# A change to a kernel

A Trainium2 kernel in Tile. Each change is traced through the code before it is run; then its result is given, and at the end why.

## The inputs

From the reference program:

~~~python
D_MODEL = 1024
BATCH = 1
SEQ = 256
DEPTH = 2
CHUNK = 64
Q_BLOCK = 128
MEM_LEN = 256
GMLP_BLOCK = 128
A_GROUPS = 4
A_CH = 128
A_WIDTH = A_GROUPS * A_CH
B_HEADS = 4
B_HEAD_DIM = 128
B_WIDTH = B_HEADS * B_HEAD_DIM
C_HEADS = 4
C_QK_DIM = 64
C_V_DIM = 2 * C_QK_DIM
C_WIDTH = C_HEADS * C_V_DIM
D_GROUPS = 8
D_WIDTH = 512
CONV_W = 3
EVEN_IN = 2 * A_WIDTH + 3 * B_WIDTH + B_HEADS
ODD_IN = 2 * (2 * C_HEADS * C_QK_DIM) + C_WIDTH + 3 * D_WIDTH
EVEN_MIX = A_WIDTH + B_WIDTH
ODD_MIX = C_WIDTH + D_WIDTH
M_HEADS = 4
M_HEAD_DIM = D_MODEL // M_HEADS
D_FF = 2816
N_EXPERTS = 8
TOP_K = 2
D_FF_EXPERT = 3584
REL_BUCKETS = 32
REL_MAX_DIST = 128
EPS = 1e-6
N_EVEN = (DEPTH + 1) // 2
N_ODD = DEPTH // 2
HEAD_DIM = 128
RET_HEADS = D_MODEL // (2 * HEAD_DIM)
RET_DK = HEAD_DIM
RET_DV = HEAD_DIM
HGRN_HEADS = D_MODEL // (2 * HEAD_DIM)
HGRN_DK = HEAD_DIM
HGRN_DV = HEAD_DIM
RET_WIDTH = RET_HEADS * RET_DV
HGRN_WIDTH = HGRN_HEADS * HGRN_DV
RET_QK_W = RET_HEADS * RET_DK
def setup_inputs(seed=0):
    out = dict(first_inputs(seed))
    for name, value in second_inputs(seed + 1).items():
        if name != "x":
            out[name + "_2"] = value
    return out
def setup_inputs(seed=0):
    import zlib
    import numpy as np
    out = dict(_drawn_inputs(seed))
    spreads = {}
    factors = {'norm_mem_q': 3.057,
     'norm_mem_kv': 3.335,
     'diff_lambda_q1': 5.048,
     'ret_norm_w_2': 8.0,
     'hgrn_norm_w_2': 8.0,
     'hgrn_lb_logits_2': 8.0,
     'norm1_w_2': 5.809,
     'norm2_w_2': 6.62,
     'ada_b_2': 3.301,
     'conv_b_2': 34.26,
     'final_norm_w_2': 7.366}
    for name, (base, spread) in spreads.items():
        noise = np.random.default_rng([zlib.crc32(name.encode()), seed]).standard_normal(out[name].shape)
        drawn = base * np.exp(spread * noise) if base else spread * noise
        out[name] = __import__('jax').numpy.asarray(drawn.astype(out[name].dtype))
    for name, factor in factors.items():
        out[name] = (out[name] * factor).astype(out[name].dtype)
    return out
~~~

## The kernel

This version passes the check below. Parts that the changes do not touch are left out, as marked.

~~~python
# ... lines 1 to 5 stand in the diff
F32 = mybir.dt.float32
F32R = mybir.dt.float32r
I32 = mybir.dt.int32
U32 = mybir.dt.uint32
U8 = mybir.dt.uint8
AF = mybir.ActivationFunctionType
ALU = mybir.AluOpType
AX = mybir.AxisListType
PSUM = bass.MemoryType.PSUM
DRAM = bass.MemoryType.DRAM
P, S, D = 128, 256, 1024
EPS = 1e-6
DFF = 2816
DFE = 3584
# ... lines 20 to 26 stand in the diff
    j, i = np.arange(P)[:, None], np.arange(P)[None, :]
    msk = [(j // (2 * m) == i // (2 * m)) & ((j // m) % 2 == 0) & ((i // m) % 2 == 1) for m in (64, 32, 16, 8, 4, 2, 1)]
    return np.ascontiguousarray(np.concatenate(msk + [j == i], 1).astype(np.uint8))
def _constants():
    i = np.arange(P)
    j2 = np.arange(S)
    parts = []
    def put(name, a):
# ... lines 35 to 37 left out
        parts.append(a)
    put("ones", np.ones((P, P)))
    put("ident", np.eye(P))
    put("tri", (i[:, None] <= j2[None, :]))
    put("stri", (i[:, None] < i[None, :]))
    put("cmask", np.where(i[None, :] <= i[:, None], 0.0, NEG))
    put("iota", np.broadcast_to(i[None, :], (P, P)))
    lev = []
    s_, t_ = i[:, None], i[None, :]
    for m in (64, 32, 16, 8, 4, 2, 1):
# ... lines 48 to 50 left out
        lev.append(np.where(right, (s_ > bd) & (s_ <= t_), (s_ > t_) & (s_ <= bd)))
# ... lines 52 to 61 left out
    rb = np.arange(512) - 255
# ... lines 63 to 76 left out
def _layout(inputs):
# ... lines 78 to 83 left out
    rows, off = [], 0
# ... lines 85 to 101 left out
    return {
        "level_masks": _LEVEL_MASKS,
        "vectors": np.ascontiguousarray(np.concatenate(cols, 1)),
        "rows": np.ascontiguousarray(np.concatenate(rows, 1)),
# ... lines 106 to 108 left out
class _Pair:
    def __init__(self, h, l):
        self.h, self.l = h, l
def block_kernel(tc, cst, *args, tap=None):
    nc = tc.nc
    V, A, T, G = nc.vector, nc.scalar, nc.tensor, nc.gpsimd
    out = args[-1]
    w = dict(zip(_ARGS, args))
    es = ExitStack()
    pp = es.enter_context(tc.tile_pool(name="persist", bufs=1))
    sp = es.enter_context(tc.tile_pool(name="small", bufs=2))
    ring = es.enter_context(tc.tile_pool(name="ring", bufs=1))
    ps = es.enter_context(tc.tile_pool(name="psum", bufs=4, space=PSUM))
    _n = [0]
    def nm(s):
        _n[0] += 1
        return f"{s}_{_n[0]}"
    def mmt(shape=(P, 512)):
# ... lines 127 to 140 stand in the diff
        np_ = nk // pieces
        for i_ in range(pieces):
            nc.sync.dma_start(raw[:, i_ * np_:(i_ + 1) * np_, :], ap[r0 + i_ * np_ * P:r0 + (i_ + 1) * np_ * P,
                                                                    c0:c0 + ncol].rearrange("(k p) n -> p k n", p=P))
        return raw
    x = pp.tile([P, 8, S], F32, name="x")
    xin = w["x_t"].rearrange("(k p) t -> p k t", p=P)
    ncore = _COLS["iota"][0] + P
    nvec, nrow = w["vectors"].shape[1], _ROWS["lam"][0] + 256
    cc = pp.tile([P, ncore], F32, name="cc")
    vt_ = pp.tile([P, nvec], F32, name="vectors")
    rw_ = pp.tile([P, nrow], F32, name="rows")
# ... lines 153 to 158 left out
    for kc in range(2):
        ahead[(("even_w_in", 0), kc * 512, 1536)] = load(("even_w_in", 0), kc * 512, 1536, pieces=2 - kc)
    nc.sync.dma_start(rw_, w["rows"][:, 0:nrow])
# ... lines 162 to 164 left out
    def con(name, pool=None, eng=None):
        o, n = _COLS[name]
        if o + n <= ncore:
            return cc[:, o:o + n]
        t = pool.tile([P, n], F32, name="c_" + name, bufs=1)
        (eng or A).dma_start(t, cst[:, o:o + n])
# ... lines 171 to 177 stand in the diff
        h = sp.tile([P, n], F32, tag="rq_h", name=nm("rqh"))
        q = sp.tile([P, n], F32, tag="rq_q", name=nm("rqq"))
        y = sp.tile([P, n], F32, tag="rq_y", name=nm("rqy"))
        b = sp.tile([P, n], I32, tag="rq_b", name=nm("rqb"))
        V.tensor_scalar(m, ss, scale, EPS, op0=ALU.mult, op1=ALU.add)
        V.tensor_scalar(b, m.bitcast(I32), 1, None, op0=ALU.logical_shift_right)
        V.tensor_scalar(y.bitcast(I32), b, -1, 0x5F3759DF, op0=ALU.mult, op1=ALU.add)
        V.tensor_scalar(h, m, -0.5, None, op0=ALU.mult)
        for _ in range(3):
            V.tensor_mul(q, y, y)
            V.tensor_mul(q, q, h)
            V.scalar_tensor_tensor(y, q, 1.5, y, op0=ALU.add, op1=ALU.mult)
        return y
    def rsqrt_cols(ss, scale):
# ... lines 192 to 194 left out
        V.tensor_scalar(m, ss, scale, EPS, op0=ALU.mult, op1=ALU.add)
        V.tensor_scalar(b, m.bitcast(I32), 1, None, op0=ALU.logical_shift_right)
        V.tensor_scalar(h, m, -0.5, None, op0=ALU.mult)
        ys = [sp.tile([P, 1], F32, tag=f"rc_y{t}", name=nm("rcy")) for t in range(2)]
        qs = [sp.tile([P, 1], F32, tag=f"rc_q{t}", name=nm("rcq")) for t in range(2)]
        for t in range(2):
            V.tensor_scalar(ys[t].bitcast(I32), b[:, t:t + 1], -1, 0x5F3759DF, op0=ALU.mult, op1=ALU.add)
        for _ in range(3):
# ... lines 203 to 209 stand in the diff
        h = pool.tile(shape, F32R, tag=tag + "h", name=nm(tag + "h"), bufs=bufs)
        l = pool.tile(shape, F32R, tag=tag + "l", name=nm(tag + "l"), bufs=bufs)
        split_into(h, l, src)
        return _Pair(h, l)
    def split_into(h, l, src):
# ... lines 215 to 231 stand in the diff
        T.matmul(o, sh, ml, start=False, stop=False)
        T.matmul(o, sl, mh, start=False, stop=stop)
    def orders(nf, nk, by_half):
        if by_half:
            return [(f, k + kk) for k in range(0, nk, 2) for f in range(nf) for kk in range(min(2, nk - k))]
        return [(f, k) for f in range(nf) for k in range(nk)]
    def fm_steps(ap, c0, X, ncol=512):
        nf = ncol // P
        banks = [mmt((P, 2, S)) for _ in range((nf + 1) // 2)]
        for kc in range(2):
            ck = chunk(ap, kc * 512, c0, ncol=ncol)
            todo = orders(nf, 4, kc == 0)
            for i, (f, k) in enumerate(todo):
# ... lines 245 to 254 left out
    def tm_steps(ap, c0, X, ncol=512):
        banks = [mmt() for _ in range(2)]
        for kc in range(2):
            ck = chunk(ap, kc * 512, c0, ncol=ncol)
            todo = orders(2, 4, kc == 0)
            for i, (t, k) in enumerate(todo):
                kk = kc * 4 + k
                wh, wl = ck(k)
                sl = slice(t * P, (t + 1) * P)
                mm3(banks[t][:, 0:ncol], X.h[:, kk, sl], X.l[:, kk, sl], wh, wl, kk == 0, kk == 7)
# ... lines 265 to 275 left out
    def proj_fm(*a, **k):
        return run(fm_steps(*a, **k))
    def proj_tm(*a, **k):
        return run(tm_steps(*a, **k))
# ... lines 280 to 286 stand in the diff
            if b == 0:
                self.acc = sq
            elif b < 3:
                V.tensor_add(self.acc, self.acc, sq)
            if b == 2:
                self.st = self.psf()
# ... lines 293 to 298 stand in the diff
            return scale
        def finish(self):
            pass
        def partial(self, sq, first):
            V.tensor_add(sq[:, 0, :], sq[:, 0, :], sq[:, 1, :])
            for t in range(2):
                T.matmul(self.st[:, t:t + 1], sq[:, 0, t * P:(t + 1) * P], ones[:, 0:1],
                         start=(first and t == 0), stop=(not first and t == 1))
        def rms(self):
            return rsqrt_cols(self.st[:, 0:2], 1.0 / D)
        def rstd(self):
            return along_free(self.rms(), self.psf)
    def along_free(r, psf):
        rb = psf()
        for t in range(2):
# ... lines 314 to 323 stand in the diff
            V.tensor_add(xs, xs, acc)
        else:
            for a in range(2):
                k = 2 * b + a
                V.scalar_tensor_tensor(x[:, k, :], acc[:, a, :], gate[:, k:k + 1], x[:, k, :],
                                       op0=ALU.mult, op1=ALU.add)
    def down(key, r0, nk, Y, y0, acc, first, last, gate=None, st=None):
        for c in range(2):
            ck = chunk(key, r0, c * 512, nk=nk)
            for f, k in orders(4, nk, not last):
                b = c * 2 + f // 2
                wh, wl = ck(k)
                mm3(acc[b][:, f % 2, :], wh[:, f * P:(f + 1) * P], wl[:, f * P:(f + 1) * P],
                    Y.h[:, y0 + k, :], Y.l[:, y0 + k, :],
                    first and k == 0 and f % 2 == 0, last and k == nk - 1 and f % 2 == 1)
                if last and k == nk - 1 and f % 2 == 1:
                    add_block(b, acc[b], gate)
                    if b > 0:
                        st.block(b - 1)
        if last:
            st.block(3)
    def outproj(key, Y, order=(0, 1), gate=None):
        acc = [mmt((P, 2, S)) for _ in range(4)]
        st = Stats(x, att)
        for i, kc in enumerate(order):
            down(key, kc * 512, 4, Y, kc * 4, acc, i == 0, i == len(order) - 1, gate, st)
        return st
    def normalise(src, Xt, scale, rb, shift=None):
        for b in range(4):
            tmp = sp.tile([P, 2, S], F32, tag="s512", name=nm("nrm"))
            for a in range(2):
                k = 2 * b + a
                V.scalar_tensor_tensor(tmp[:, a, :], src[:, k, :], scale[:, k:k + 1], rb,
                                       op0=ALU.mult, op1=ALU.mult)
            if shift is None:
                split_into(Xt.h[:, 2 * b:2 * b + 2, :], Xt.l[:, 2 * b:2 * b + 2, :], tmp)
            else:
                for a in range(2):
                    k = 2 * b + a
                    A.activation(Xt.h[:, k, :], tmp[:, a, :], AF.Identity, bias=shift[:, k:k + 1])
                    V.scalar_tensor_tensor(Xt.l[:, k, :], tmp[:, a, :], shift[:, k:k + 1], Xt.h[:, k, :],
                                           op0=ALU.add, op1=ALU.subtract)
        return Xt
    def new_X():
        return _Pair(pp.tile([P, 8, S], F32R, tag="xh", name=nm("xh")),
                     pp.tile([P, 8, S], F32R, tag="xl", name=nm("xl")))
    def ybuf(dt=F32R, shape=(P, 8, S)):
# ... lines 371 to 377 stand in the diff
        scale = st.scaled(scale)
        xu = _Pair(ybuf(F32R, (P, 8, S + 2)), ybuf(F32R, (P, 8, S + 2)))
        if shift is not None:
            A.activation(xu.h[:, :, S], shift, AF.Copy)
            V.tensor_sub(xu.h[:, :, S + 1], shift, xu.h[:, :, S])
        for k in range(8):
# ... lines 384 to 390 stand in the diff
        if shift is not None:
            bc = sp.tile([P, 4], F32, tag="lzb", name=nm("lzb"))
            A.activation(bc, rp[:, 0:4], AF.Copy)
        n = S if shift is None else S + 2
        banks = [fn() for fn in tile_fns]
        for kc in range(2):
            ck = chunk(ap, kc * 512, c0)
            for f, k in orders(4, 4, kc == 0):
                kk = kc * 4 + k
                wh, wl = ck(k)
                fs = slice(f * P, (f + 1) * P)
# ... lines 402 to 404 left out
        for f in range(4):
            if shift is not None:
                V.tensor_reduce(bc[:, f:f + 1], banks[f][:, S:S + 2], AX.X, ALU.add)
            V.tensor_mul(dst[:, f, :], banks[f][:, 0:S], rb)
            post(f, None if bc is None else bc[:, f:f + 1])
        X = normalise(st.src, new_X(), scale, rb, shift)
        st.finish()
        return X
    def ptranspose(srcs, dst):
        pt = att()
        for i, s_ in enumerate(srcs):
            T.transpose(pt[:, i * P:(i + 1) * P], s_, ident)
        return pt
    kvs = {}
    def mem_norm(l, pool, mpool, tag):
        memt = mpool.tile([P, 8, S], F32, tag=tag, name=nm("memt"))
        nc.sync.dma_start(memt, w["mem_t"].rearrange("(k p) t -> p k t", p=P))
        if l == 0:
            kvs["rb"] = pool.tile([P, S], F32, name="memr")
            A.activation(kvs["rb"], stats_of(memt, mmt).rstd(), AF.Copy)
        kvs["M"] = _Pair(pool.tile([P, 8, S], F32R, tag="mh", name=nm("mh")),
                         pool.tile([P, 8, S], F32R, tag="ml", name=nm("ml")))
        normalise(memt, kvs["M"], vec["norm_mem_kv"][:, l * 8:], kvs["rb"])
    def mem_kv(l, pool):
        M = kvs["M"]
# ... lines 430 to 441 left out
    def mem_attention(l, st, fill, after=None):
        fill(3)
        X = norm(st, vec["norm_mem_q"][:, l * 8:])
# ... lines 445 to 447 left out
        with tc.tile_pool(name=nm("ma"), bufs=2) as mp, tc.tile_pool(name=nm("mb"), bufs=1) as mq:
            for hg in range(2):
# ... lines 450 to 453 left out
                for qt in range(2):
# ... lines 455 to 460 left out
                    pr = mp.tile([P, 2, S], F32, tag="pr", name=nm("pr"))
                    softmax(lg, pr, 2)
                    pt = ptranspose([pr[:, h, m * P:(m + 1) * P] for h in range(2) for m in range(2)], None)
# ... lines 464 to 476 left out
    def softmax(lg, pr, nh, bias_fn=None):
# ... lines 478 to 480 left out
        V.tensor_reduce(mx, lg, AX.X, ALU.max, negate=True)
        if bias_fn is not None:
            mx = bias_fn(mx)
        for h in range(nh):
            A.activation(pr[:, h, :], lg[:, h, :], AF.Exp, bias=mx[:, h:h + 1], accum_out=sm[:, h:h + 1])
        V.reciprocal(rs, sm)
        n = pr.shape[-1]
        V.tensor_mul(pr, pr, rs.rearrange("p (h o) -> p h o", o=1).to_broadcast([P, nh, n]))
    def even_mixer(st, kvp):
        wi = ("even_w_in", 0)
        Yp = _Pair(None, None)
        with tc.tile_pool(name="em", bufs=1) as ep:
# ... lines 493 to 495 left out
            X = lazy_proj(st, wi, 1536, vec["norm_mix"], None, k, lambda f, bias: None,
                          (att, att, mmt, mmt))
            for i, b in enumerate(proj_fm(wi, 1024, X)):
                A.activation(q[:, 2 * i:2 * i + 2, :], b, AF.Copy, scale=128.0 ** -0.5)
            mem_norm(0, kvp, kvp, "vt")
            fs = split(row["fw"].rearrange("p (k n) -> p k n", k=8), ep, "fs")
            fb = row["fb"]
            nz = ep.tile([P, 2, 4], F32, name="nz")
            fp = att()
            for t in range(2):
# ... lines 506 to 513 stand in the diff
            A.activation(az, az, AF.Exp, scale=-1.0)
            A.activation(az, az, AF.Ln, bias=1.0)
            V.scalar_tensor_tensor(nls, nz, 0.0, az, op0=ALU.max, op1=ALU.add)
            ncq = ep.tile([P, 2, 4], F32, name="ncq")
            cqp = att()
# ... lines 519 to 522 left out
            for t, b in enumerate(proj_tm(wi, 2048, X)):
                A.activation(vv[:, t, :], b, AF.Copy)
            Yp.h, Yp.l = ybuf(), ybuf()
            for qt in range(2):
# ... lines 527 to 529 left out
                for hp in range(2):
                    lg = att((P, 2, S))
                    for hh in range(2):
# ... lines 533 to 535 left out
                        T.matmul(lg[:, hh, 0:n], nls[:, 0, h:h + 1].to_broadcast([P, P]), tri[:, 0:n], start=False,
                                 stop=(qt == 0 and hh == 1))
                        if qt == 1:
                            T.matmul(lg[:, hh, P:S], nls[:, 1, h:h + 1].to_broadcast([P, P]), tri[:, 0:P], start=False, stop=(hh == 1))
# ... lines 540 to 550 left out
                for m in range(qt + 1):
                    pt = ptranspose([sb[:, h, m * P:(m + 1) * P] for h in range(4)], None)
# ... lines 553 to 558 left out
                qs = slice(qt * P, (qt + 1) * P)
# ... lines 560 to 567 left out
            def gelu2(b, dst):
# ... lines 569 to 572 left out
                A.activation(sq, sq, AF.Tanh, scale=GELU_C)
                V.scalar_tensor_tensor(dst, sq, 1.0, b, op0=ALU.add, op1=ALU.mult)
            v2 = ep.tile([P, 2, 512], F32, name="v2")
            for t, b in enumerate(proj_tm(wi, 512, X)):
# ... lines 577 to 580 left out
                V.tensor_reduce(ss, sq.rearrange("p (g c) -> p g c", g=4), AX.X, ALU.add)
                r = rsqrt(ss, 4, 0.25 / 128.0)
                V.tensor_scalar(r, r, 0.25, None, op0=ALU.mult)
                for g in range(4):
                    gs = slice(g * P, (g + 1) * P)
                    V.scalar_tensor_tensor(v2[:, t, gs], v2[:, t, gs], r[:, g:g + 1], vg[:, gs],
                                           op0=ALU.mult, op1=ALU.mult)
            for t, b in enumerate(proj_tm(wi, 0, X)):
                u2 = ep.tile([P, 512], F32, tag="u2", name=nm("u2"))
                gelu2(b, u2)
                mx = att((P, 4, P))
                for g in range(4):
                    T.matmul(mx[:, g, :], wT[:, g, :], v2[:, t, g * P:(g + 1) * P], start=(g == 0), stop=(g == 3))
                for g in range(4):
                    V.scalar_tensor_tensor(u2[:, g * P:(g + 1) * P], mx[:, g, :], hb[:, g:g + 1],
                                           u2[:, g * P:(g + 1) * P], op0=ALU.add, op1=ALU.mult)
                pt = ptranspose([u2[:, g * P:(g + 1) * P] for g in range(4)], None)
# ... lines 598 to 604 stand in the diff
        nch = (DFF + 511) // 512
        for n in range(nch):
            n0 = n * 512
            nc_ = min(512, DFF - n0)
# ... lines 609 to 618 stand in the diff
                split_into(hid.h[:, 2 * i:2 * i + 2, :], hid.l[:, 2 * i:2 * i + 2, :], hf)
            if pend is not None:
                down(*pend, False)
            pend = (wd, n0, nf, hid, 0, acc, n == 0)
        down(*pend, True, gate, st)
        return st
    def silu2(b, _, fp):
        t = fp.tile([P, 2, S], F32, tag="th", name=nm("th"))
        A.activation(t, b, AF.Tanh, scale=0.5)
        V.scalar_tensor_tensor(t, t, 1.0, b, op0=ALU.add, op1=ALU.mult)
        return t
    def rel_bias_tiles(pool, dpool):
        bucket = con("bucket", pool)
        rb = row["rb"]
        scr = dpool.tile([P * 2048 + 512], F32, name="scr")
        for h in range(4):
            b = att()
            T.matmul(b, rb[:, h:h + 1].to_broadcast([P, P]), bucket, start=True, stop=True)
# ... lines 637 to 655 left out
    def heads_to_features(o, Yp, h0, t, gain):
        pt = ptranspose([o[:, h, :] for h in range(4)], None)
        for h in range(4):
            src = pt[:, h * P:(h + 1) * P]
# ... lines 660 to 662 left out
    def odd_mixer(st, scr, fill):
        wi = ("odd_w_in", 0)
        fill(3)
        X = norm(st, vec["norm_mix"][:, 8:])
        fill(1)
        Yp = _Pair(None, None)
        with tc.tile_pool(name="om", bufs=1) as ep:
# ... lines 670 to 695 left out
            for qt in range(2):
                n = (qt + 1) * P
                o = att((P, 4, P))
                for hp in range(2):
                    hs = slice(hp * 2, hp * 2 + 2)
                    prs, rss = [], []
                    for mp in range(2):
                        pr = ep.tile([P, 2, S], F32, tag=f"pr{mp}", name=nm("pr"))
# ... lines 704 to 725 left out
                    pt = ptranspose([prs[0][:, hh, m * P:(m + 1) * P] for m in range(qt + 1) for hh in range(2)], None)
# ... lines 727 to 742 left out
            for i, b in enumerate(proj_fm(wi, 2048, X)):
                yc = ep.tile([P, 2, S], F32, tag="yc", name=nm("yc"))
                for a in range(2):
                    f = 2 * i + a
                    V.tensor_scalar(yc[:, a, :], hs[:, f, :], cw[:, 8 + f:9 + f], None, op0=ALU.mult)
                    for j in (1, 0):
                        d = 2 - j
                        V.scalar_tensor_tensor(yc[:, a, d:S], hs[:, f, 0:S - d], cw[:, j * 4 + f:j * 4 + f + 1],
                                               yc[:, a, d:S], op0=ALU.mult, op1=ALU.add)
# ... lines 752 to 755 left out
    def moe(st):
        with tc.tile_pool(name="moe", bufs=1) as ep:
            xg = ep.tile([P, 8, S], F32, tag="GT", name="xg")
            scale = vec["norm_ffn"][:, 8:]
            for kk in range(8):
                A.activation(xg[:, kk, :], x[:, kk, :], AF.Copy, scale=scale[:, kk:kk + 1])
            r = st.rms()
            rwt = row["rw"].rearrange("p (k n) -> p k n", k=8)
            lp = att()
            for kk in range(8):
                T.matmul(lp[0:NE, 0:S], rwt[:, kk, :], xg[:, kk, :], start=(kk == 0), stop=(kk == 7))
            lgT = ep.tile([NE, S], F32, name="lgT")
            V.tensor_copy(lgT, lp[0:NE, 0:S])
            lt = att()
            for t in range(2):
                T.transpose(lt[:, t * NE:(t + 1) * NE], lgT[:, t * P:(t + 1) * P], ident[0:NE, 0:NE])
            lg = ep.tile([P, 2, NE], F32, name="lg")
# ... lines 773 to 786 stand in the diff
            for t in range(2):
                V.max(top[:, t, :], lg[:, t, :])
                V.max_index(idx[:, t, :], top[:, t, :], lg[:, t, :])
# ... lines 790 to 805 stand in the diff
            most = ep.tile([P, 1], F32, name="most")
            mosti = ep.tile([P, 1], I32, name="mosti")
            V.tensor_reduce(most, cq[:, 0:NE], AX.X, ALU.max)
# ... lines 809 to 814 stand in the diff
            A.activation(ge[:, :, 1], ge[:, :, 1], AF.Exp)
            V.tensor_scalar(ge[:, :, 0], ge[:, :, 1], 1.0, None, op0=ALU.add)
            V.reciprocal(ge[:, :, 0], ge[:, :, 0])
            V.tensor_mul(ge[:, :, 1], ge[:, :, 1], ge[:, :, 0])
            for t in range(2):
                V.tensor_scalar(C[:, t, :], sel[:, t, 0, :], ge[:, t, 0:1], None, op0=ALU.mult)
                V.scalar_tensor_tensor(C[:, t, :], sel[:, t, 1, :], ge[:, t, 1:2], C[:, t, :],
                                       op0=ALU.mult, op1=ALU.add)
            state = {}
            def places(base):
                state["Gm"] = ep.tile([P, 2, NE, P], F32R, tag="Gm", name=nm("Gm"))
                state["GT"] = ep.tile([P, NE, S], F32R, tag="GT", name=nm("GT"))
                state["gs"] = ep.tile([P, NE], F32, tag="gs", name=nm("gs"))
                state["pos"] = pos
                if base:
                    state["pos"] = ep.tile([P, 2, NE], F32, name="pos2")
                    V.tensor_scalar(state["pos"], pos, float(base), None, op0=ALU.subtract)
            def gather(pr):
                Gm, GT, ps_ = state["Gm"], state["GT"], state["pos"]
                for e in (2 * pr, 2 * pr + 1):
# ... lines 835 to 841 stand in the diff
                    for a in range(2):
                        kk = 2 * kp + a
                        for t in range(2):
                            for i, src in enumerate((xp.h, xp.l)):
                                T.matmul(b[:, a, :], src[:, t, kk * P:(kk + 1) * P],
                                         Gm[:, t, 2 * pr:2 * pr + 2, :],
                                         start=(a == 0 and t == 0 and i == 0), stop=(a == 1 and t == 1 and i == 1))
                    split_into(H.h[:, 2 * kp:2 * kp + 2, :], H.l[:, 2 * kp:2 * kp + 2, :], b)
                pt = ptranspose([Gm[:, t, 2 * pr + i, :].bitcast(F32) for i in range(2) for t in range(2)], None)
                A.activation(GT[:, 2 * pr:2 * pr + 2, :], pt.rearrange("p (i t) -> p i t", i=2), AF.Copy)
                gb = att()
                for i in range(2):
                    e = 2 * pr + i
                    for t in range(2):
                        T.matmul(gb[:, i:i + 1], Gm[:, t, e, :].bitcast(F32), C[:, t, e:e + 1],
                                 start=(i == 0 and t == 0), stop=(i == 1 and t == 1))
                V.tensor_copy(state["gs"][:, 2 * pr:2 * pr + 2], gb[:, 0:2])
                return H
            def expert_proj(ap, c0, H, sl):
                b = mmt()
                for kc in range(2):
                    ck = chunk(ap, kc * 512, c0)
# ... lines 864 to 868 left out
            def expert_down(e, n, hid, acc):
                last = n == DFE // 512 - 1
# ... lines 871 to 875 left out
                if last:
                    yt = ybuf(F32R, (P, 2, D))
                    GT, gs = state["GT"], state["gs"][:, e:e + 1]
                    for c in range(2):
                        cs = slice(c * 512, (c + 1) * 512)
                        A.activation(yt[:, 0, cs], acc[c], AF.Copy, scale=gs)
                        V.scalar_tensor_tensor(yt[:, 1, cs], acc[c], gs, yt[:, 0, cs], op0=ALU.mult, op1=ALU.subtract)
                    for b in range(4):
                        o = mmt((P, 2, S))
                        for a in range(2):
                            ds = slice((2 * b + a) * P, (2 * b + a + 1) * P)
# ... lines 887 to 889 left out
            def round_(base):
                places(base)
                pend = None
                H = gather(0)
                for e in range(NE):
                    acc = [att() for _ in range(2)]
                    sl = slice((e % 2) * P, (e % 2 + 1) * P)
                    He = H
                    for n in range(DFE // 512):
                        gb = expert_proj(("moe_w_gate", 0, e), n * 512, He, sl)
                        th = ep.tile([P, 512], F32, tag="th", name=nm("th"), bufs=2)
                        A.activation(th, gb, AF.Tanh, scale=0.5)
                        V.scalar_tensor_tensor(th, th, 1.0, gb, op0=ALU.add, op1=ALU.mult)
                        ub = expert_proj(("moe_w_up", 0, e), n * 512, He, sl)
                        V.scalar_tensor_tensor(th, th, 0.5, ub, op0=ALU.mult, op1=ALU.mult)
                        pt = ptranspose([th[:, f * P:(f + 1) * P] for f in range(4)], None)
                        hid = split(pt.rearrange("p (f s) -> p f s", f=4), ep, "hid", bufs=2)
                        if pend is not None:
                            expert_down(*pend)
                        pend = (e, n, hid, acc)
                        if e % 2 == 1 and n == 3 and e < NE - 1:
# ... lines 911 to 923 stand in the diff
            acc = sp.tile([P, 512], F32, tag="adaa", name=nm("adaa"), bufs=1)
            for kc in range(2):
                raw = load(("ada_w_2", l), kc * 512, n * 512)
                for k in range(4):
                    kk = kc * 4 + k
                    if kk == 0:
                        V.tensor_scalar(acc, raw[:, k, :], cact[:, kk:kk + 1], None, op0=ALU.mult)
                    else:
                        V.scalar_tensor_tensor(acc, raw[:, k, :], cact[:, kk:kk + 1], acc, op0=ALU.mult, op1=ALU.add)
# ... lines 933 to 935 left out
            for f in range(4):
                T.matmul(cb[:, f:f + 1], acc[:, f * P:(f + 1) * P], ones[:, 0:1], start=(f == 0), stop=(f == 3))
            V.tensor_add(cols[:, n * 4:n * 4 + 4], cb[:, 0:4], vec["ada_b_2"][:, l * 48 + n * 4:l * 48 + n * 4 + 4])
            yield
    def modulation(cols, nvec, base):
        sc = sp.tile([P, 8], F32, tag="modsc", name=nm("modsc"))
        V.scalar_tensor_tensor(sc, cols[:, base + 8:base + 16], 1.0, nvec[:, 0:8], op0=ALU.add, op1=ALU.mult)
        return sc, cols[:, base:base + 8]
    def hybrid_mixer(l, st, cols, lb, omlb, levr, lmask, cpool):
        wi = ("w_in_2", l)
        sc, sh = modulation(cols, vec["norm1_w_2"][:, l * 8:], 0)
        Yp = _Pair(None, None)
        with tc.tile_pool(name="hm", bufs=1) as ep:
# ... lines 949 to 969 left out
            for t in range(2):
                pt = ptranspose([lft[:, h, t * P:(t + 1) * P] for h in range(4)], None)
# ... lines 972 to 1036 left out
            for c0, scale in ((0, 1.0), (512, 128.0 ** -0.5)):
                dst = ep.tile([P, 4, S], F32, name=nm("rot"), tag="hk" if c0 else "hq")
                for i, b in enumerate(proj_fm(wi, c0, X)):
# ... lines 1040 to 1045 left out
                    cs = rc.rearrange("p (o n) -> p o n", o=1).to_broadcast([P, 2, S])
# ... lines 1047 to 1085 left out
    def conv_silu2(l):
        cw, cb = vec["conv_w_2"][:, l * 66:], vec["conv_b_2"][:, l * 22:]
        def act(b, f0, fp):
            nf = 2
            a = fp.tile([P, 2, S], F32, tag="ca", name=nm("ca"))
            for i in range(nf):
                f = f0 + i
                V.tensor_scalar(a[:, i, :], b[:, i, :], cw[:, 44 + f:45 + f], cb[:, f:f + 1], op0=ALU.mult, op1=ALU.add)
                for j in (1, 0):
                    d = 2 - j
                    V.scalar_tensor_tensor(a[:, i, d:S], b[:, i, 0:S - d], cw[:, j * 22 + f:j * 22 + f + 1],
                                           a[:, i, d:S], op0=ALU.mult, op1=ALU.add)
            t = fp.tile([P, 2, S], F32, tag="th", name=nm("th"))
            A.activation(t, a, AF.Tanh, scale=0.5)
            V.scalar_tensor_tensor(t, t, 1.0, a, op0=ALU.add, op1=ALU.mult)
            return t
        return act
    def filler(gens):
        gens = list(gens)
        def fill(n):
            while n > 0 and gens:
# ... lines 1107 to 1109 left out
                except StopIteration:
                    gens.pop(0)
        return fill
    adac = [pp.tile([P, 48], F32, name=f"adac{l}") for l in range(2)]
    cact = pp.tile([P, 8], F32, name="cact")
    A.activation(cact, vec["c_2"][:, 0:8], AF.Tanh, scale=0.5)
# ... lines 1116 to 1122 stand in the diff
        if tap: tap("mix0", x)
        st = mem_attention(0, st, filler([mem_kv(0, kvp)]), lambda pool: mem_norm(1, kvp, pool, "memt"))
        if tap: tap("mem0", x)
        fill = filler([mem_kv(1, kvp)])
        with tc.tile_pool(name="ff0", bufs=2) as fp:
            fill(3)
            X = norm(st, vec["norm_ffn"])
            scr = rel_bias_tiles(fp, dpool)
            fill(1)
            st = ffn(X, ("ffn_w_gate", 0), ("ffn_w_up", 0), ("ffn_w_down", 0), silu2, fp)
        if tap: tap("ffn0", x)
        st = odd_mixer(st, scr, fill)
        if tap: tap("mix1", x)
        st = mem_attention(1, st, fill)
        if tap: tap("mem1", x)
    side[0](999)
    side[0] = None
    moe(st)
    if tap: tap("ffn1", x)
    def final_norm(st, name, after):
        rb = st.rstd()
        for b in range(4):
            for k in (2 * b, 2 * b + 1):
                V.scalar_tensor_tensor(x[:, k, :], x[:, k, :], vec[name][:, k:k + 1], rb, op0=ALU.mult, op1=ALU.mult)
            after(b)
    class ChainedStats(Stats):
        def __init__(self, g, pool):
            self.g, self.src, self.psf = g, x, mmt
# ... lines 1151 to 1156 stand in the diff
                A.activation(sq, x[:, 2 * b:2 * b + 2, :], AF.Square)
                for a in range(2):
                    for t in range(2):
                        T.matmul(self.st[:, 2 * t:2 * t + 2], sq[:, a, t * P:(t + 1) * P], g2[:, 2 * b + a, :],
                                 start=(b + a + t == 0), stop=(b == 3 and a == 1 and t == 1))
        def close(self):
# ... lines 1163 to 1167 left out
            r2 = rsqrt_cols(m, 1.0 / D)
            rr = [sp.tile([P, 1], F32, tag=f"cs_r{t}", name=nm("csr")) for t in range(2)]
            for t in range(2):
                V.tensor_mul(rr[t], r[t], r2[t])
            rb = along_free(rr, mmt)
            self.rb = along_free(r, mmt)
            return rb
        def rstd(self):
            return self.close()
        def scaled(self, scale):
            sc = sp.tile([P, 8], F32, tag="cs_s", name=nm("css"))
            V.tensor_mul(sc, scale[:, 0:8], self.g[:, 0:8])
# ... lines 1180 to 1183 left out
    with tc.tile_pool(name="b2", bufs=1) as bp:
        st = ChainedStats(vec["norm_final"], bp)
# ... lines 1186 to 1201 left out
        V.tensor_scalar(omlb, lb, -1.0, 1.0, op0=ALU.mult, op1=ALU.add)
# ... lines 1203 to 1208 left out
        for l in range(2):
            st = hybrid_mixer(l, st, adac[l], lb, omlb, levr, lmask, cpool)
            if tap: tap(f"hyb{l}", x)
            with tc.tile_pool(name=nm("cf"), bufs=2) as fp:
                sc, sh = modulation(adac[l], vec["norm2_w_2"][:, l * 8:], 24)
                zt = fp.tile([P, 4, S], F32, name=nm("zt"), bufs=1)
                X = lazy_proj(st, ("w_gate_2", l), 0, sc, sh, zt,
# ... lines 1216 to 1222 stand in the diff
    es.close()
_LARGE = ['even_w_in', 'even_w_out', 'odd_w_in', 'odd_w_out', 'mem_w_q', 'mem_w_kv', 'mem_w_o', 'ffn_w_gate',
          'ffn_w_up', 'ffn_w_down', 'moe_w_gate', 'moe_w_up', 'moe_w_down', 'w_in_2', 'w_out_2', 'ada_w_2',
          'w_gate_2', 'w_val_2', 'w_down_2']
_LAID = ['level_masks', 'vectors', 'rows', 'x_t', 'mem_t']
_ARGS = _LAID + _LARGE
def kernel(**inputs):
    import numpy as _np
    import concourse.bacc as _bacc
    import concourse.tile as _tile
    from concourse import mybir as _mybir
    from concourse.bass_utils import run_bass_kernel_spmd as _run
# ... lines 1235 to 1240 left out
    args = [nc.dram_tensor(n, a.shape, _mybir.dt.from_np(a.dtype), kind="ExternalInput").ap()
            for n, a in arrays.items()]
    args.append(nc.dram_tensor("out_0_dram", (D, S), F32, kind="ExternalOutput").ap())
# ... lines 1244 to 1248 left out
~~~

## The check

Each version is built for the chip and then run in the instruction-level simulator with its race detector on. The run must end, and the outputs must be finite and agree with the reference within bounds. A version can fail by a data race, a semaphore race, a deadlock, NaN or inf, wrong values, a read of memory that it has not written, or a refusal by the build. The simulator fills memory that was never written with NaN and refuses most reads of bytes that still belong to an earlier tile. Tile gives a tile its slot at its first write; tiles of one tag take their slots in the order in which the code first writes them, while other ready work may be reordered; a deadlock over slots is found when the kernel is built.

## Change 1, to the kernel above

~~~diff
--- before.py
+++ after.py
@@ -1,5 +1,5 @@
 import math
-from contextlib import ExitStack
+from contextlib import ExitStack, nullcontext
 import numpy as np
 import concourse.bass as bass
 from concourse import mybir
@@ -20,7 +20,6 @@
 NE = 8
 NEG = -1.0e30
 LAM_INIT = 0.8 - 0.6 * math.exp(-0.3)
-LOW = 0
 GELU_C = math.sqrt(2.0 / math.pi)
 _COLS = {}
 def _level_masks():
@@ -127,14 +126,17 @@
         return ps.tile(list(shape), F32, tag="mm", name=nm("mm"))
     def att(shape=(P, 512)):
         return ps.tile(list(shape), F32, tag="at", name=nm("at"))
-    rings = [(ring, 5, 4, True)]
+    spare = [None]
     side = [None, 0]
     ahead = {}
-    def load(key, r0, c0, nk=4, ncol=512, pieces=1):
-        if rings[-1][3] and (key, r0, c0) in ahead:
+    split_ahead = {}
+    pin = [None, 0]
+    def load(key, r0, c0, nk=4, ncol=512, pieces=1, raw=None):
+        if spare[0] is None and (key, r0, c0) in ahead:
             return ahead.pop((key, r0, c0))
-        pool, nraw, _, _ = rings[-1]
-        raw = pool.tile([P, nk, ncol], F32, tag="raw", name=nm("raw"), bufs=nraw)
+        if raw is None:
+            pool, nraw = (ring, 5) if spare[0] is None else (spare[0], 1)
+            raw = pool.tile([P, nk, ncol], F32, tag="raw", name=nm("raw"), bufs=nraw)
         ap = w[key[0]]
         for i_ in key[1:]:
             ap = ap[i_]
@@ -171,7 +173,7 @@
         return t
     def rows(name, t, eng=None):
         o, n = _ROWS[name]
-        (eng or A).dma_start(t, w["rows"][:, o:o + n])
+        (eng or nc.sync).dma_start(t, w["rows"][:, o:o + n])
     ident, tri, stri, cmask, iota, ones = (con(k) for k in ("ident", "tri", "stri", "cmask", "iota", "ones"))
     def rsqrt(ss, n, scale):
         m = sp.tile([P, n], F32, tag="rq_m", name=nm("rqm"))
@@ -203,7 +205,8 @@
             for t in range(2):
                 V.scalar_tensor_tensor(qs[t], ys[t], h[:, t:t + 1], ys[t], op0=ALU.mult, op1=ALU.mult)
             for t in range(2):
-                V.scalar_tensor_tensor(ys[t], qs[t], 1.5, ys[t], op0=ALU.add, op1=ALU.mult)
+                last = V.scalar_tensor_tensor(ys[t], qs[t], 1.5, ys[t], op0=ALU.add, op1=ALU.mult)
+        pin[0] = last
         return ys
     def split(src, pool, tag, shape=None, bufs=None):
         shape = list(shape or src.shape)
@@ -215,17 +218,24 @@
         A.activation(h, src, AF.Copy)
         V.tensor_sub(l, src, h)
     def chunk(key, r0, c0, nk=4, ncol=512):
+        if spare[0] is not None:
+            def one(k):
+                p_ = split(load(key, r0 + k * P, c0, 1, ncol), spare[0], "w", bufs=1)
+                return p_.h[:, 0, :], p_.l[:, 0, :]
+            return one
+        if (key, r0, c0) in split_ahead:
+            return split_ahead.pop((key, r0, c0))
         parts = []
-        step = rings[-1][2]
-        for k0 in range(0, nk, step):
-            raw = load(key, r0 + k0 * P, c0, min(step, nk - k0), ncol)
-            for j in range(0, min(step, nk - k0), 2):
+        raw = load(key, r0, c0, nk, ncol)
+        hold = tc.issue_after(pin[0].ins) if pin[0] is not None and pin[1] <= 0 else nullcontext()
+        pin[1] -= 1
+        with hold:
+            for j in range(0, nk, 2):
                 parts.append(split(raw[:, j:j + 2, :], ring, "w", bufs=5))
         if side[0] is not None:
             side[1] += 1
             if side[1] % 2 == 0:
-                with tc.high_priority(offset=-LOW):
-                    side[0](1)
+                side[0](1)
         return lambda k: (parts[k // 2].h[:, k % 2, :], parts[k // 2].l[:, k % 2, :])
     def mm3(o, sh, sl, mh, ml, start, stop):
         T.matmul(o, sh, mh, start=start, stop=False)
@@ -280,7 +290,11 @@
     class Stats:
         def __init__(self, src, psf):
             self.src, self.psf = src, psf
-            self.acc = None
+            self.acc, self.done = None, False
+        def all(self):
+            for b in range(4):
+                self.block(b)
+            return self
         def block(self, b):
             sq = sp.tile([P, 2, S], F32, tag="sq", name=nm("sq"), bufs=3)
             self.square(sq, b)
@@ -293,6 +307,7 @@
                 self.partial(self.acc, True)
             elif b == 3:
                 self.partial(sq, False)
+                self.done = True
         def square(self, sq, b):
             A.activation(sq, self.src[:, 2 * b:2 * b + 2, :], AF.Square)
         def scaled(self, scale):
@@ -314,10 +329,7 @@
             T.matmul(rb[:, t * P:(t + 1) * P], r[t].to_broadcast([P, P]), ident, start=(t == 0), stop=(t == 1))
         return rb[:, 0:S]
     def stats_of(src, psf=None):
-        st = Stats(src, psf or att)
-        for b in range(4):
-            st.block(b)
-        return st
+        return Stats(src, psf or att).all()
     def add_block(b, acc, gate=None):
         xs = x[:, 2 * b:2 * b + 2, :]
         if gate is None:
@@ -371,7 +383,9 @@
         return pp.tile(list(shape), dt, tag="y", name=nm("y"), bufs=2)
     def norm(st, scale, shift=None):
         scale = st.scaled(scale)
-        X = normalise(st.src, new_X(), scale, st.rstd(), shift)
+        rb = st.rstd()
+        pin[1] = 1
+        X = normalise(st.src, new_X(), scale, rb, shift)
         st.finish()
         return X
     def lazy_proj(st, ap, c0, scale, shift, dst, post, tile_fns):
@@ -384,7 +398,10 @@
             A.activation(xu.h[:, k, 0:S], st.src[:, k, :], AF.Copy, scale=scale[:, k:k + 1])
             V.scalar_tensor_tensor(xu.l[:, k, 0:S], st.src[:, k, :], scale[:, k:k + 1], xu.h[:, k, 0:S],
                                    op0=ALU.mult, op1=ALU.subtract)
+        if not st.done:
+            st.all()
         rp = st.rstd()
+        pin[1] = 2
         rb = sp.tile([P, S], F32, tag="lzr", name=nm("lzr"), bufs=1)
         A.activation(rb, rp, AF.Copy)
         bc = None
@@ -506,8 +523,10 @@
                 for kk in range(8):
                     mm3(fp[:, t * 4:t * 4 + 4], X.h[:, kk, t * P:(t + 1) * P], X.l[:, kk, t * P:(t + 1) * P],
                         fs.h[:, kk, :], fs.l[:, kk, :], t == 0 and kk == 0, t == 1 and kk == 7)
-            for t in range(2):
-                V.scalar_tensor_tensor(nz[:, t, :], fp[:, t * 4:t * 4 + 4], -1.0, fb, op0=ALU.mult, op1=ALU.subtract)
+            with tc.issue_after(pin[0].ins):
+                for t in range(2):
+                    V.scalar_tensor_tensor(nz[:, t, :], fp[:, t * 4:t * 4 + 4], -1.0, fb, op0=ALU.mult,
+                                           op1=ALU.subtract)
             az = ep.tile([P, 2, 4], F32, name="az")
             nls = ep.tile([P, 2, 4], F32, name="nls")
             V.scalar_tensor_tensor(az, nz, -1.0, nz, op0=ALU.mult, op1=ALU.max)
@@ -598,7 +617,7 @@
                 split_into(Yp.h[:, 0:4, t * P:(t + 1) * P], Yp.l[:, 0:4, t * P:(t + 1) * P],
                            pt.rearrange("p (g q) -> p g q", g=4))
         return outproj(("even_w_out", 0), Yp, order=(1, 0))
-    def ffn(X, wg, wu, wd, act, fp, gate=None, gb=None):
+    def ffn(X, wg, wu, wd, act, fp, gate=None, gb0=None):
         acc = [att((P, 2, S)) for _ in range(4)]
         st = Stats(x, mmt)
         pend = None
@@ -609,10 +628,12 @@
             nf = nc_ // P
             hid = _Pair(fp.tile([P, 4, S], F32R, tag="hh", name=nm("hh")),
                         fp.tile([P, 4, S], F32R, tag="hl", name=nm("hl")))
-            if n > 0 or gb is None:
+            if n > 0 or not gb0:
                 gb = proj_fm(wg, n0, X, ncol=nc_)
-            g2 = [act(b, n * 4 + 2 * i, fp) for i, b in enumerate(gb)]
+                g2 = [act(b, n * 4 + 2 * i, fp) for i, b in enumerate(gb)]
             ub = proj_fm(wu, n0, X, ncol=nc_)
+            if n == 0 and gb0:
+                g2 = [act(b, 2 * i, fp) for i, b in enumerate(gb0)]
             for i, b in enumerate(ub):
                 hf = fp.tile([P, 2, S], F32, tag="hf", name=nm("hf"))
                 V.scalar_tensor_tensor(hf, g2[i], 0.5, b, op0=ALU.mult, op1=ALU.mult)
@@ -773,14 +794,13 @@
             for t in range(2):
                 V.tensor_scalar(lg[:, t, :], lt[:, t * NE:(t + 1) * NE], r[t], None, op0=ALU.mult)
             xp = _Pair(ybuf(F32R, (P, 2, D)), ep.tile([P, 2, D], F32R, name="xsl"))
+            pts = []
             for t in range(2):
                 for c in range(2):
-                    cs = slice(c * 512, (c + 1) * 512)
                     pt = mmt()
                     for k in range(4):
                         T.transpose(pt[:, k * P:(k + 1) * P], xg[:, c * 4 + k, t * P:(t + 1) * P], ident)
-                    A.activation(xp.h[:, t, cs], pt, AF.Copy, scale=r[t])
-                    V.scalar_tensor_tensor(xp.l[:, t, cs], pt, r[t], xp.h[:, t, cs], op0=ALU.mult, op1=ALU.subtract)
+                    pts.append((t, slice(c * 512, (c + 1) * 512), pt))
             top = ep.tile([P, 2, 8], F32, name="top")
             idx = ep.tile([P, 2, 8], U32, name="idx")
             idf = ep.tile([P, 2, 2], F32, name="idf")
@@ -790,16 +810,10 @@
             V.tensor_copy(idf, idx[:, :, 0:2])
             sel = ep.tile([P, 2, 2, NE], F32, name="sel")
             M = ep.tile([P, 2, NE], F32, name="M")
-            for t in range(2):
-                for j in range(2):
-                    V.tensor_scalar(sel[:, t, j, :], iota[:, 0:NE], idf[:, t, j:j + 1], None, op0=ALU.is_equal)
-                V.tensor_add(M[:, t, :], sel[:, t, 0, :], sel[:, t, 1, :])
-            pq = att()
-            T.matmul(pq[:, 0:NE], stri, M[:, 0, :], start=True, stop=False)
-            T.matmul(pq[:, NE:2 * NE], ones, M[:, 0, :], start=False, stop=False)
-            T.matmul(pq[:, NE:2 * NE], stri, M[:, 1, :], start=False, stop=True)
-            pos = ep.tile([P, 2, NE], F32, name="pos")
-            V.tensor_copy(pos, pq[:, 0:2 * NE].rearrange("p (t e) -> p t e", t=2))
+            for j in range(2):
+                V.tensor_tensor(sel[:, :, j, :], iota[:, 0:NE].rearrange("p (o n) -> p o n", o=1).to_broadcast([P, 2, NE]),
+                                idf[:, :, j:j + 1].to_broadcast([P, 2, NE]), op=ALU.is_equal)
+            V.tensor_add(M, sel[:, :, 0, :], sel[:, :, 1, :])
             cq = att()
             T.matmul(cq[:, 0:NE], ones, M[:, 0, :], start=True, stop=False)
             T.matmul(cq[:, 0:NE], ones, M[:, 1, :], start=False, stop=True)
@@ -809,6 +823,15 @@
             V.tensor_copy(mosti, most)
             load_most = nc.values_load(mosti[0:1, 0:1], min_val=0, max_val=S,
                                        skip_runtime_bounds_check_because="a count of at most 256 tokens")
+            pq = att()
+            T.matmul(pq[:, 0:NE], stri, M[:, 0, :], start=True, stop=False)
+            T.matmul(pq[:, NE:2 * NE], ones, M[:, 0, :], start=False, stop=False)
+            T.matmul(pq[:, NE:2 * NE], stri, M[:, 1, :], start=False, stop=True)
+            pos = ep.tile([P, 2, NE], F32, name="pos")
+            V.tensor_copy(pos, pq[:, 0:2 * NE].rearrange("p (t e) -> p t e", t=2))
+            for t, cs, pt in pts:
+                A.activation(xp.h[:, t, cs], pt, AF.Copy, scale=r[t])
+                V.scalar_tensor_tensor(xp.l[:, t, cs], pt, r[t], xp.h[:, t, cs], op0=ALU.mult, op1=ALU.subtract)
             ge = ep.tile([P, 2, 2], F32, name="ge")
             C = ep.tile([P, 2, NE], F32, name="C")
             V.tensor_sub(ge[:, :, 1], top[:, :, 1], top[:, :, 0])
@@ -835,7 +858,7 @@
                     for t in range(2):
                         V.tensor_scalar(Gm[:, t, e, :], iota, ps_[:, t, e:e + 1], M[:, t, e:e + 1],
                                         op0=ALU.is_equal, op1=ALU.mult)
-                H = new_X() if pr % 2 else _Pair(ep.tile([P, 8, S], F32R, tag="Hh", name=nm("Hh")),
+                H = new_X() if pr % 2 and spare[0] is None else _Pair(ep.tile([P, 8, S], F32R, tag="Hh", name=nm("Hh")),
                                                  ep.tile([P, 8, S], F32R, tag="Hl", name=nm("Hl")))
                 for kp in range(4):
                     b = att((P, 2, S))
@@ -911,13 +934,19 @@
                             H = gather(e // 2 + 1)
                 expert_down(*pend)
             wg0, wu0 = ("moe_w_gate", 0, 0), ("moe_w_up", 0, 0)
-            for key, r0, c0 in ((wg0, 0, 0), (wg0, 512, 0), (wu0, 0, 0), (wu0, 512, 0), (wg0, 0, 512)):
-                ahead[(key, r0, c0)] = load(key, r0, c0)
+            for r0 in (0, 512):
+                split_ahead[(wg0, r0, 0)] = chunk(wg0, r0, 0)
+            held = {(wu0, 512, 0): "xh", (wg0, 512, 512): "xl"}
+            for key, r0, c0 in ((wu0, 0, 0), (wu0, 512, 0), (wg0, 0, 512), (wg0, 512, 512), (wu0, 0, 512),
+                                (wu0, 512, 512), (("moe_w_down", 0, 0), 0, 0)):
+                tag = held.get((key, r0, c0))
+                raw = pp.tile([P, 4, 512], F32, tag=tag, name=nm("held")) if tag else None
+                ahead[(key, r0, c0)] = load(key, r0, c0, raw=raw)
             with tc.If(load_most > P):
                 with tc.tile_pool(name="ring2", bufs=1) as r2:
-                    rings.append((r2, 1, 2, False))
+                    spare[0] = r2
                     round_(P)
-                    rings.pop()
+                    spare[0] = None
             round_(0)
     def ada(l, cact, cols):
         for n in range(12):
@@ -1116,7 +1145,7 @@
     V.scalar_tensor_tensor(cact, cact, 1.0, vec["c_2"][:, 0:8], op0=ALU.add, op1=ALU.mult)
     V.tensor_scalar(cact, cact, 0.5, None, op0=ALU.mult)
     side[0] = filler([ada(l, cact, adac[l]) for l in range(2)])
-    st = stats_of(x)
+    st = Stats(x, att)
     dpool = es.enter_context(tc.tile_pool(name="dscr", bufs=1, space=DRAM))
     with tc.tile_pool(name="kvp", bufs=1) as kvp:
         st = even_mixer(st, kvp)
@@ -1151,6 +1180,7 @@
             g2 = pool.tile([P, 8, 2], F32, name="cs_g")
             G.memset(g2, 1.0)
             V.tensor_mul(g2[:, :, 1], g[:, 0:8], g[:, 0:8])
+            self.done = True
             self.st = mmt()
             for b in range(4):
                 sq = sp.tile([P, 2, S], F32, tag="sq", name=nm("sq"), bufs=3)
@@ -1216,7 +1246,7 @@
                               lambda f, bias: A.activation(zt[:, f, :], zt[:, f, :], AF.Identity, bias=bias),
                               (att, att, mmt, mmt))
                 st = ffn(X, ("w_gate_2", l), ("w_val_2", l), ("w_down_2", l), conv_silu2(l), fp,
-                         gate=adac[l][:, 40:48], gb=[zt[:, 0:2, :], zt[:, 2:4, :]])
+                         gate=adac[l][:, 40:48], gb0=[zt[:, 0:2, :], zt[:, 2:4, :]])
             if tap: tap(f"cffn{l}", x)
     od = out.rearrange("(k p) t -> p k t", p=P)
     final_norm(st, "final_norm_w_2", lambda b: nc.sync.dma_start(od[:, 2 * b:2 * b + 2, :], x[:, 2 * b:2 * b + 2, :]))
~~~

### Trace

1. Hunks in order.
- `nullcontext` imported, `LOW` removed: names only.
- `load`: `rings` replaced by `spare`, `split_ahead`, `pin`; optional `raw`; tag "raw" keeps 5 slots in `ring`, 1 in `ring2`.
- `rows`: default queue ScalarE to SyncE.
- `rsqrt_cols`: `pin[0]` keeps its last VectorE instruction.
- `chunk`: one-row lazy path for `ring2`; `split_ahead` lookup; splits under `issue_after`; filler loses `high_priority`.
- `Stats.done`, `Stats.all`, `stats_of`.
- `norm`, `lazy_proj`: set `pin[1]`; first statistics deferred.
- `nz` under `issue_after`.
- `ffn`: with `gb0`, `act` moves after the up projection.
- `moe`: the four "mm" transposes are evacuated later; `sel` by broadcast `tensor_tensor`; `pq` after `cq`.
- `gather`: `new_X()` only outside the spare round.
- Prefetch: two chunks split ahead (tags "wh", "wl"), seven raw loads, two in tags "xh" and "xl".
- `ChainedStats.done`; `gb0` at the call.

2. Pins. Can `issue_after` close a cycle? Every edge runs from an instruction traced later to `pin[0]`, traced earlier, on VectorE, the same direction as a data edge. A cycle then needs a slot that the chain behind `pin[0]` waits for and that a held split must free. The tiles that chain writes, such as "rc_*", "sq" and PSUM tiles, are each released by readers traced earlier. First `lazy_proj`: `st.rstd()` sets `pin[0]`, `pin[1] = 2`; chunks kc 0 and 1 see 2 and 1 and run free, the next sees 0 and is held. `pin[0]` is therefore not `None` at the `nz` block. After `norm`, one chunk is free. Does a pin cross into the `If`? The spare path returns before `hold`. After the `If`, `pin[0]` is the `st.rms()` instruction at the top of `moe`, an edge to something long finished.

3. Deferred statistics. `even_mixer` gets `Stats(x, att)` with `done` False. `lazy_proj` writes `xu` from `st.src` and `scale` alone, then `st.all()` runs blocks 0 to 3, writes `self.st` through `partial`, and `rstd` reads columns 0:2. PSUM "at": `self.st`, `rb`, then two `banks`, four of four, as before, and the first two are released by `rsqrt_cols` and the copy to "lzr". Statistics from `outproj` and `ffn` reach `st.block(3)` in `down`, which sets `done`. `ChainedStats.__init__` sets it itself, so `all` never touches its missing `acc`.

4. `rows` on SyncE: still a hardware-descriptor DMA, plain copy if the dtypes match. Its call sites are left out.

5. `ffn` with `gb0`. At n = 0 `ub` takes two "mm" banks, then `act` reads `zt` in SBUF, with f0 = 0 and 2, equal to the old `n * 4 + 2 * i`. `not gb0` on a list of two is False. For n ≥ 1 and for `gb0=None` the order is the old one. "th" has two slots and two tiles, both read by `hf`.

6. MoE head. `pts` holds four "mm" tiles, all four slots. Between their writes and the evacuation loop the only PSUM tiles written are `att()` tiles (`cq`, `pq`), and the readers need `r`, `pt` and `xp.h`, none of which waits on "mm". `sel[:, :, j, :]` is [P, 2, 8]; both inputs are fp32 SBUF broadcasts of that shape starting at partition 0, a form `softmax` builds with `to_broadcast`. `iota == idf` is the same comparison as before. `idf` is written by `V.tensor_copy(idf, idx[:, :, 0:2])` ahead of it. `pos` is written before `places`. In `pq` only the first matmul has `start=True`; the second finds cleared bits in columns 8:16 and overwrites, the third adds, as the Trainium skill, PSUM — Partial Sum Buffer, describes for one bank.

7. Prefetch counts before the `If`. `chunk(wg0, 0, 0)` and `chunk(wg0, 512, 0)`: two raw tiles, four "wh" and four "wl" tiles of five slots. Both raw tiles are released by their splits. Then seven loads, two held elsewhere: (wu,0,0), (wg,0,512), (wu,0,512), (wu,512,512), (wd,0,0) are five "raw" tiles in five slots. All writes can finish before the `If` starts. `side[0]` is `None` here, so no filler adds raw loads. Held tiles are 4 × 512 × 4 = 8192 bytes, equal to 8 × 256 × 4, so "xh" and "xl" do not grow; the previous owner, `X` of `mem_attention`, has no reader left in `moe`.

8. Inside the `If`. Does anything ask for a held slot? `gather` has `pr % 2 and spare[0] is None`, so `H` comes from "Hh"/"Hl", not "xh"/"xl". `chunk` tests `spare[0]` before `split_ahead`, and `load` skips `ahead`, so nothing is popped. Splits go to `ring2`, not to the four occupied `ring` slots.

9. One "Hh" slot inside the `If`. `gather(e // 2 + 1)` is traced at e = 1, n = 3, while `He` (pair 0) is still read for n = 4, 5, 6. The new `H` write waits for those reads. Do they wait on the gather? The gather writes b0 to b3, `pt`, `gb`, all "at". Live "at" slots: `acc` of expert 1 holds two from `expert_down(1, 0)` on, until its last step. Two remain. b0 is written and its reader `split_into(H.h…)` needs the "Hh" slot; b1 likewise; b2 has no slot. The n = 4 `ptranspose` tile is "at" and is written after b2, b3, `pt`, `gb` in tag order.

10. What releases old `H`? The gate and up matmuls of n = 4, 5, 6. Each `expert_proj` takes an "mm" tile; `gb` and `ub` are released by the VectorE operations on `th`. "th" has `bufs=2`: th4 and th5 get slots once th2 and th3 are transposed, which was traced before the gather. th6 needs th4's slot, released only by the n = 4 transposes, which wait behind b2. Without th6, gb6 and ub6 are never read, but their matmuls need only an "mm" slot to write: four slots exist, gb4, ub4, gb5, ub5 are all released through th4 and th5. So gb6 and ub6 can be written, and that alone releases `H`.

11. Other blockers for those matmuls. They need `ring2` "raw", "wh", "wl", one slot each, in write order: gate4, up4, then `expert_down(1, 3)`, traced at n = 4, then gate5. The down-3 weight tiles are released by matmuls needing hid3 (transposed before the gather) and `acc`, already owned: they pass. Next gate5, up5, then `expert_down(1, 4)`. Its first weight tile takes the only "wh" slot and its reader needs hid4, which needs the n = 4 `pt`. The gate6 weights come after it in tag order and cannot get the slot. Lines 871 to 875 are left out; the prefetch key `("moe_w_down", 0, 0), 0, 0` shows the down weights pass through `load`.

12. The cycle: gate6 weights wait on down-4 weights, which wait on hid4, on `pt` of n = 4, on b2's slot, on b0's reader, on the "Hh" slot, on the gate6 matmuls reading old `H`. The old code alternated "xh" and "Hh", so pair 1 had a free slot.

13. Outside the `If`, `new_X()` for pair 1 comes at e = 1, after the held tiles are split at e = 0, n = 0 and 1, so the slots are free there.

14. Weighing. The cycle of step 12 follows from slot counts and tag order on every schedule, and the `If` body is scheduled whether or not it runs. Nothing earlier was found to fail; a space refusal is unlikely since `ring2` shrinks. The forecast is a slot deadlock found at build.

Verdict before the run: it deadlocks (chance of passing: 6 in 100).

### Result

The version deadlocked.

~~~text
DeadlockException: Deadlock detected!
Tile Hh_1931_9981 (needed by I-9992, InstActivation from kernel.py::218) is waiting for a slot of tag 'Hh' of pool 'moe' (bufs=1); all of that tag's slots are held by Hh_1080_7417.
Tile at_1935_10005 (needed by I-10006, InstMatmult from kernel.py::869) is waiting for a slot of tag 'at' of pool 'psum' (bufs=4); all of that tag's slots are held by at_1612_9022, at_1613_9023, at_1933_9983, at_1934_9994.
Tile raw_2077_10447 (needed by I-10448, InstDMACopy from kernel.py::145) is waiting for a slot of tag 'raw' of pool 'ring2' (bufs=1); all of that tag's slots are held by raw_2074_10438.
Tile wh_2075_10440 (needed by I-10442, InstActivation from kernel.py::218) is waiting for a slot of tag 'wh' of pool 'ring2' (bufs=1); all of that tag's slots are held by wh_2072_10431.
If the tiles on a line above must be live at the same time, raise bufs= for their tag or give some of them another tag.
  line 1274, in kernel: with _tile.TileContext(nc) as tc:
~~~

## Trying a fix

Steps 9 to 12 found this cycle: Hh_1931 waits for Hh_1080, at_1935 for the pair at_1933 and at_1934, and raw_2077 and wh_2075 queue behind raw_2074 and wh_2072. In the spare round, the gather must follow the last reads of old `H`.

~~~diff
--- before.py
+++ after.py
@@ -931,5 +931,5 @@
                             expert_down(*pend)
                         pend = (e, n, hid, acc)
-                        if e % 2 == 1 and n == 3 and e < NE - 1:
+                        if e % 2 == 1 and n == (3 if spare[0] is None else DFE // 512 - 1) and e < NE - 1:
                             H = gather(e // 2 + 1)
                 expert_down(*pend)
~~~

In the spare round the gather comes at n = 6, after every projection that reads `He`, so code order alone frees "Hh". Two "at" slots suffice for its tiles, each read before the second next. Experts start with `He = H`, so the order of values holds. The held tiles and the normal round stay as they are. The patch adds no space, but step 14's shrinking `ring2` is doubtful: raw, wh and wl take 6 KiB per partition. A hidden second fault remains possible. Chance of passing: 83 in 100.

The patched version passed the check.

The pass confirms that a later gather in the spare round removes the deadlock; the patched version was not run on a chip, and no result printed shows whether the `load_most > P` branch was taken. The patch cures the fault and keeps single "Hh" and "Hl" slots, and moves that round's gather behind the projections of n = 4 to 6. "Must follow" is too strong: a second slot for both tags would break the wait too, for 16 KiB more per partition, though no run shows that this fits.

## Why change 1 failed

The deciding rules are Tile's: a tile waits for a free slot of its tag, as the message shows, and tiles of one tag are first written in code order. With one `H` slot, a gather traced before the last reader of the old `H` waits for that reader, and here the reader also waits for the gather, through the "at" slots and the single-slot weight tags. Before the change, odd pairs took `new_X()`, so its tags supplied a second slot and the n == 3 line was safe.

On a chip. The build stops while the instructions are being ordered, so no program exists and nothing reaches a chip.

The trace in hindsight. The forecast of a deadlock was right, by the real cause; steps 9 to 12 decided it. Step 11 rested on the left-out body of `expert_down`, and the later weight tiles named as waiting in the message fit it.

Step 14 is false in "`ring2` shrinks": it grows from one two-row raw tile, 4096 bytes per partition, to three one-row tiles, 3 × 2048 = 6144. The patched version still fitted.

Step 2 judged harmless the edges by which a pin from before the `If` holds splits after it. The patched version keeps those edges and passed, so the check accepts them. Step 4 rested on left-out call sites; the pass covers them, and the values traced in steps 3, 5 and 6, only as part of the whole.

To carry over. When a change makes two alternating buffers share one `bufs=1` tag, find the last reader of the old tile and check that the new tile's write is traced after it. If it is not, list each slot the early writer holds and check whether the remaining readers need that tag, directly or through another tag whose slots are all taken.
